# A change to a kernel

A Trainium2 kernel in raw Bass. Each change is traced through the code before it is run; then its result is given, and at the end why.

## The inputs

From the reference program:

~~~python
D_MODEL = 1024
BATCH = 1
SEQ = 512
DEPTH = 2
BLOCK = 128
EPS = 1e-6
HEAD_DIM = 64
SB_HEADS = 8
SW_HEADS = 8
SW_KV_HEADS = 2
SW_GROUP = SW_HEADS // SW_KV_HEADS
WINDOW = 128
SB_WIDTH = SB_HEADS * HEAD_DIM
SW_Q_WIDTH = SW_HEADS * HEAD_DIM
SW_KV_WIDTH = SW_KV_HEADS * HEAD_DIM
EVEN_SPLITS = [SB_WIDTH, SB_WIDTH, SB_WIDTH, SW_Q_WIDTH, SW_KV_WIDTH, SW_KV_WIDTH]
EVEN_IN_WIDTH = sum(EVEN_SPLITS)
EVEN_OUT_WIDTH = SB_WIDTH + SW_Q_WIDTH
REL_BUCKETS = 32
REL_MAX_DIST = 128
MLA_HEADS = 16
MLA_NOPE_DIM = 64
MLA_ROPE_DIM = 32
MLA_V_DIM = 64
MLA_Q_RANK = 384
MLA_KV_RANK = 256
MLA_DOWN_WIDTH = MLA_Q_RANK + MLA_KV_RANK + MLA_ROPE_DIM
ROPE_THETA = 10000.0
FFN_HIDDEN = -(-8 * D_MODEL // (3 * 256)) * 256
N_EVEN = (DEPTH + 1) // 2
N_ODD = DEPTH // 2
F32 = jnp.float32
DEPTH_2 = 1
MIX_DIM = D_MODEL
RWKV_HEADS = 8
RWKV_HEAD_DIM = 64
RWKV_DIM = RWKV_HEADS * RWKV_HEAD_DIM
LORA_W = 64
LORA_A = 64
LORA_G = 128
DIFF_HEADS = 4
DIFF_HEAD_DIM = 64
Q_BLOCK = 128
def setup_inputs(seed=0):
    out = dict(first_inputs(seed))
    for name, value in second_inputs(seed + 1).items():
        if name != "x":
            out[name + "_2"] = value
    return out
def setup_inputs(seed=0):
    import zlib
    import numpy as np
    out = dict(_drawn_inputs(seed))
    spreads = {}
    factors = {'even_sinks': 2.958,
     'mla_q_norm': 8.0,
     'mla_kv_norm': 7.014,
     'k_k_2': 8.0,
     'ln_x_b_2': 5.959,
     'lambda_q1_2': 4.301,
     'lambda_k1_2': 4.157,
     'lambda_q2_2': 5.789,
     'conv_b_2': 3.486}
    for name, (base, spread) in spreads.items():
        noise = np.random.default_rng([zlib.crc32(name.encode()), seed]).standard_normal(out[name].shape)
        drawn = base * np.exp(spread * noise) if base else spread * noise
        out[name] = __import__('jax').numpy.asarray(drawn.astype(out[name].dtype))
    for name, factor in factors.items():
        out[name] = (out[name] * factor).astype(out[name].dtype)
    return out
~~~

## The kernel

This version passes the check below. Parts that the changes do not touch are left out, as marked.

~~~python
from contextlib import ExitStack
import math
import numpy as np
import concourse.bass as bass
from concourse import mybir
F32 = mybir.dt.float32
F32R = mybir.dt.float32r
BF16 = mybir.dt.bfloat16
I32 = mybir.dt.int32
ACT = mybir.ActivationFunctionType
ALU = mybir.AluOpType
AX = mybir.AxisListType
P = 128
SEQ = 512
# ... lines 15 to 24 left out
CH = 64
NCH = SEQ // CH
# ... lines 27 to 29 left out
CONST_COLS = {}
def constants():
# ... lines 32 to 34 left out
    def put(name, a):
        full = np.zeros((P, a.shape[1]), np.float32)
        full[: a.shape[0]] = a
        at = sum(c.shape[1] for c in cols)
# ... lines 39 to 137 left out
def build(nc, d, out, scratch, stages):
# ... lines 139 to 155 left out
    with ExitStack() as ctx:
# ... lines 157 to 161 left out
        bank = [banks[:, 512 * i:512 * (i + 1)] for i in range(8)]
# ... lines 163 to 178 left out
        ARENA = 101 * 256
        with nc.sbuf_tensor("under_arena", [P, ARENA], F32R) as under_arena:
            pass
        arena = sb("arena", [P, ARENA])
        def C(name):
            at, n = CONST_COLS[name]
            return con[:, at:at + n]
        ident = C("ident")
        taken = [0]
        def region(n, *shape):
            a = arena[:, taken[0]:taken[0] + n]
            taken[0] += n
            assert taken[0] <= ARENA, taken[0] * 4
            if len(shape) == 2:
                return a.rearrange("p (a b) -> p a b", b=shape[1])
            if len(shape) == 3:
                return a.rearrange("p (a b c) -> p a b c", b=shape[1], c=shape[2])
            if len(shape) == 4:
                return a.rearrange("p (a b c e) -> p a b c e", b=shape[1], c=shape[2], e=shape[3])
            return a
# ... lines 199 to 325 left out
        rw_vbd = sem("rw_vbd")
        rw_bq = sem("rw_bq")
        rw_al = sem("rw_al")
        rw_a2 = sem("rw_a2")
        pe_link = sem("pe_link")
        rw_am = sem("rw_am")
        rw_turn = sem("rw_turn")
        rw_tok = sem("rw_tok")
# ... lines 334 to 337 left out
        rw_p = sem("rw_p")
        rw_pc = sem("rw_pc")
        rw_u = sem("rw_u")
        rw_uc = sem("rw_uc")
        rw_s = sem("rw_s")
        rw_st = sem("rw_st")
        rw_y = sem("rw_y")
# ... lines 345 to 353 left out
        NS = region(1024, 2, 512)
# ... lines 355 to 366 left out
        base1 = taken[0]
# ... lines 368 to 386 left out
        QL_AT = [sb_at + 1280 + 512 * t for t in range(3)] + [1280]
        SBL_AT = [sb_at + 3072 + 1280 * i for i in range(3)] + [otok_at]
        def sb_tile(n, lower=False):
            at = (qa_at, ka_at)[n // 4] + 512 * (n % 4)
            if lower:
                at = QL_AT[n] if n < 4 else base0 + 512 * (n - 4)
            return slice(at, at + SEQ)
# ... lines 394 to 408 left out
        own_hi, own_lo = (under_arena[:, base1 + UW * i:base1 + UW * (i + 1)] for i in range(2))
        gain_row = arena[:, fin_at:fin_at + D]
        fin = arena[:, fin_at + D:fin_at + D + ST * D].rearrange("p (a n) -> p a n", n=D)
        early_hi, early_lo = (under_arena[:, at:at + 1024].rearrange("p (a b) -> p a b", b=512) for at in early_at)
        taken[0] = base1
# ... lines 414 to 418 left out
        PTm = arena[:, latent_at:latent_at + 4 * 512].rearrange("p (a b) -> p a b", b=512)
# ... lines 420 to 426 left out
        taken[0] = base1
        rr = region(4 * SEQ, 4, SEQ)
        sgw = region(4 * SEQ, 4, SEQ)
        kk = region(4 * SEQ, 4, SEQ)
        vv = region(4 * SEQ, 4, SEQ)
        aa = region(4 * SEQ, 4, SEQ)
        lora1 = region(SEQ)
        decay = region(4 * 4 * NCH, 4, 4, NCH)
        base2 = taken[0]
        qd = region(8 * SEQ, 8, SEQ)
        kd = region(8 * SEQ, 8, SEQ)
        vd = [NTMP[:, 0, :]] + [region(512) for _ in range(3)]
        taken[0] -= 3 * 512
        lamv = posb
        odt = rstd.rearrange("p (a b) -> p a b", b=P)
        KRr, KRk = rr, sgw
        KRrk = arena[:, base1:base1 + 8 * SEQ].rearrange("p (a t s) -> p a t s", a=2, t=4)
        lora0 = NS[:, 1, :]
        cmid, cend, fac, facl = (decay[:, i, :, :] for i in range(4))
        wup = NTMP
        resets = NS[:, 0, :]
        taken[0] = base0
        RT = region(5 * 512, 5, 512)
        sq_acc2, rstd1 = RT[:, 0, :], RT[:, 1, :]
        shift = RT[:, 2:5, :]
        raw_a, raw_b = (w_raw[:, (first["mix_out"] + i) % 2, :] for i in range(2))
        Ak = raw_a.rearrange("p (a b) -> p a b", b=CH)
# ... lines 454 to 456 left out
        Xc = XTs
        otok_d = under_split[:, 6144:8192].rearrange("p (a b) -> p a b", b=512)
        outer = NS.rearrange("p a b -> p (a b)")
        taken[0] = base2
        KV = region(512, 2, 4, CH)
        KKtok = region(512, 2, 4, CH)
        Vc = region(4 * CH, 4, CH)
        Toff = region(4 * BL, 4, BL)
        taken[0] = base2 + 4096
        late_xt = region(2048)
        AR = region(1024, 2, 2, 4 * CH)
        S = region(512, 2, 4, CH)
        XTbd = [x.rearrange("p (a b) -> p a b", b=P) for x in (under_split[:, 4096:6144], late_xt)]
        Pn, U = (NS[:, i, 0:4 * CH].rearrange("p (a b) -> p a b", b=CH) for i in range(2))
        taken[0] = base0
        Aq = region(NCH * 4 * BL, NCH * 4, BL)
        bonus_in = region(4 * CH, 4, CH)
        VAtok = region(1024, 2, 2, 4, CH)
# ... lines 475 to 483 left out
        wneg, wsum, wrinv = (small[:, at:at + 8].rearrange("p (a k) -> p a k", k=2) for at in (90, 106, 188))
# ... lines 485 to 505 left out
        def rwkv_tile(j):
            if j >= 12:
                return (lora0, lora1)[j - 12]
            return (rr, kk, vv)[j // 4][:, j % 4, :]
        c0 = vcol["conv_w_2"]
        def V3(i, c, tap, half):
            at = c0 + 44 * tap + 22 * half + c
            return vec[:, bass.ds(i * 2 + at, 1)]
        def VB(i, c, half):
            at = vcol["conv_b_2"] + 22 * half + c
# ... lines 516 to 590 left out
        def units_read():
# ... lines 592 to 594 left out
            for u, (stage, _) in enumerate(units):
# ... lines 596 to 599 left out
                elif stage.endswith("_down") and ffn_name in hid_base:
# ... lines 601 to 636 left out
        def chunk(n):
            return slice(n * CH, (n + 1) * CH)
        def base_of(h):
# ... lines 640 to 647 stand in the diff
            return x.rearrange("p (a b) -> p a b", a=4)
        def compact(b, at=0):
            return pairs(bank[b][:, at:at + 4 * CH])
        def two_banks(b, at=0):
            both = banks[:, 512 * b:512 * (b + 2)].rearrange("p (e x) -> p e x", e=2)
            return both[:, :, at:at + 2 * CH].rearrange("p e (a d) -> p a e d", a=2)
        def by_pair(x):
            return x.rearrange("p (a e) d -> p a e d", a=2)
        def feature_blocks(x):
            return x.rearrange("p (a b) -> p a b", b=P)
        def token_major(half, t):
# ... lines 659 to 664 stand in the diff
            return bank[6 if c else 7][:, 0:4 * BL]
        inv = nc.dram_tensor("inverse_blocks", (3, P, BL * BL), F32, kind="Internal").ap()
        VAR, GATE = (4, 5), (6, 7)
        CENTRE = (4, 5, 7, 4)
        ABANK = (7, 5, 7, 6)
        PRE = (4, 5, 7, 4, 5, 7, 4, 5)
        TURN_BANK = (0, 1, 0, 1, 6, 7, 0, 1)
        EVEN_OUT = ((0, 7), (2, 2), (1, 7), (3, 2))
# ... lines 673 to 676 left out
        SBOFF = {0: 0, 1: 512, 3: 896, 2: 1024}
# ... lines 678 to 684 left out
        def _(sp):
# ... lines 686 to 734 left out
            while u < NU:
# ... lines 736 to 756 left out
                else:
# ... lines 758 to 760 left out
                    if u == first["mix_out"] + 1:
                        sp.wait_ge(rw_t, NCH)
# ... lines 763 to 775 left out
        def _(pool):
# ... lines 777 to 807 left out
            for s in stages:
# ... lines 809 to 815 left out
                if s == "ffn2":
                    sum_squares("post")
                    at = vcol["ln_ffn_post_2"]
# ... lines 819 to 830 left out
                if s == "mix2":
# ... lines 832 to 841 left out
                    for t in range(4):
# ... lines 843 to 845 left out
                        link(pool.tensor_tensor(kk[:, t, :], kk[:, t, :], RT[:, 3, :], ALU.mult))
                        pool.tensor_tensor(kk[:, t, :], kk[:, t, :], RT[:, 2, :], ALU.mult).then_inc(rw_rk, 1)
# ... lines 848 to 875 left out
                    def bonus(c):
                        if c >= 1:
                            pool.wait_ge(rw_a2, 2 * c)
                        r_k = V("r_k_2", 0, 4).unsqueeze(2).broadcast_to([P, 4, CH])
                        link(pool.tensor_tensor(bonus_in, KRr[:, :, chunk(c)], kk[:, :, chunk(c)], ALU.mult))
                        pool.tensor_tensor(bonus_in, bonus_in, r_k, ALU.mult).then_inc(rw_bq, 1)
                        pool.wait_ge(rw_bq, c + 1)
                    def value_rows(c):
                        if c >= 1:
                            pool.wait_ge(rw_turn, 2 * c - 1)
                        pool.tensor_copy(Vc, vv[:, :, chunk(c)]).then_inc(rw_vbd, 1)
                        pool.wait_ge(rw_vbd, c + 1)
                    def inner_rows(first, last):
                        for h in range(2):
                            m = pool.tensor_copy(Aq[quarter(2 * h), 4 * first:4 * last, :],
                                                 Ak[quarter(2 * h), 4 * first:4 * last, quarter(1)])
                            if h == 0:
                                link(m)
# ... lines 894 to 899 left out
                    inner_rows(1, NCH)
                    pool.wait_ge(rw_al, 2)
                    for c in range(1, NCH):
# ... lines 903 to 905 left out
        def _(act):
# ... lines 907 to 913 left out
            def split(u):
# ... lines 915 to 919 left out
                for to, frm in split_pieces(u, w_raw, w_hi):
                    last = act.activation(to, frm, ACT.Copy)
# ... lines 922 to 930 left out
            def high(name, p):
                k = tile_at(name, p)
                act.wait_ge(*x_ready(name, p))
                act.activation(XH[:, k, :], X[:, k, :], ACT.Copy, scale=gain_of(name, k)).then_inc(norm_hi, 1)
# ... lines 935 to 942 left out
            def up_split():
# ... lines 944 to 946 left out
                act.activation(w_hi[:, u % 2, :], w_raw[:, u % 2, :], ACT.Copy).then_inc(w_hi_ready, 1)
            def turned_kept(k):
                act.wait_ge(turned, 10 + k + 1)
                act.activation(X[:, k, :], bank[TURN_BANK[k]][:, :], ACT.Copy).then_inc(turned_out, 1)
            def own_split(u):
                act.wait_ge(w_loaded[u % 2], 16 * (u // 2 + 1))
                act.wait_ge(gn_out, 4)
                act.wait_ge(rw_yc, NCH)
                act.activation(own_hi, w_raw[:, u % 2, :], ACT.Copy).then_inc(w_hi_ready, 1)
# ... lines 956 to 959 left out
            def attention(name, between=lambda n: None):
                A = ATT[name]
                groups, g0, h0 = A["list"], A["g0"], A["h0"]
                def evacuate(n):
# ... lines 964 to 969 left out
                    act.activation(PTb[:, g % 2, lo:hi], bank[3 + g % 2][:, lo:hi], ACT.Copy).then_inc(at_pt, 1)
# ... lines 971 to 988 left out
            def latent_attention(half):
                A = ATT[f"mla{half}"]
                groups, g0 = A["list"], A["g0"]
                def evacuate(n):
# ... lines 993 to 998 left out
                    act.activation(PTm[:, g % 4, lo:hi], bank[3 + g % 2][:, lo:hi], ACT.Copy).then_inc(at_pt, 1)
                def pair_high(p):
                    act.wait_ge(at_o, g0 + 6 * p + 6)
                    pp = 4 * half + p
                    act.activation(latent_pair(pp)[0], bank[5 + pp % 2][:, :], ACT.Copy).then_inc(ot_hi, 1)
# ... lines 1004 to 1021 left out
            def banded_attention():
                def evacuate(n):
# ... lines 1024 to 1027 left out
                    act.activation(PTw[:, n % 4, 0:2 * P * tiles], bank[n % 2][:, 0:2 * P * tiles],
                                   ACT.Copy).then_inc(wn_pt, 1)
# ... lines 1030 to 1048 left out
            def even_out_high(m):
                t, at = EVEN_OUT[m]
                act.wait_ge(wn_o, 8 if m < 2 else 16)
                act.activation(XH[:, 4 + t, :], bank[at][:, :], ACT.Copy).then_inc(ot_hi, 1)
# ... lines 1053 to 1062 left out
            def query_key_high(n):
                act.wait_ge(lin_free, lin_base["even"] + n + 1)
                act.activation(under_arena[:, sb_tile(n)], arena[:, sb_tile(n, True)], ACT.Copy).then_inc(sb_round, 1)
# ... lines 1066 to 1087 left out
            def out_pair(t):
# ... lines 1089 to 1091 left out
                act.activation(sb_out(t)[0], bank[SBOUT][:, :], ACT.Copy).then_inc(sb_ohi, 1)
# ... lines 1093 to 1107 left out
            def even():
                high("even", 0)
                act.wait_ge(w_first, 16)
                act.activation(w_hi[:, 0, 0:1024], w_raw[:, 0, 0:1024], ACT.Copy).then_inc(w_hi_ready, 1)
# ... lines 1112 to 1114 left out
                act.activation(w_hi[:, 0, 1024:2048], w_raw[:, 0, 1024:2048], ACT.Copy).then_inc(w_hi_ready, 1)
# ... lines 1116 to 1136 left out
            def ffn_hidden_split(s, u0, j):
                for c in range(2):
                    k = 2 * j + c
                    to = XH[:, k % 4, :] if j else early_hi[:, c, :]
                    act.activation(to, hid[:, k, :], ACT.Copy).then_inc(hs_hi, 1)
            def ffn(s):
# ... lines 1143 to 1145 left out
                def up_high(i, last=False):
# ... lines 1147 to 1151 left out
                    act.activation(w_hi[:, (u0 + 1) % 2, :], w_raw[:, (u0 + 1) % 2, :], ACT.Copy).then_inc(w_hi_ready, 1)
                def body(i):
# ... lines 1154 to 1165 left out
                    else:
                        act.wait_ge(w_loaded[u0 % 2], i * 16 + 16 * (u0 // 2 + 2))
                        act.wait_ge(g_ready, i * 2 + (h0 + 2))
                        act.activation(w_hi[:, u0 % 2, :], w_raw[:, u0 % 2, :], ACT.Copy).then_inc(w_hi_ready, 1)
# ... lines 1170 to 1198 left out
                with act.Fori(0, 4) as i:
                    for c in range(2):
# ... lines 1201 to 1203 left out
                        act.activation(w_hi[:, slot, :], w_raw[:, slot, :], ACT.Copy).then_inc(w_hi_ready, 1)
                        for e in range(2):
                            act.activation(XH[:, 2 * c + e:2 * c + e + 1, :],
                                           hid[:, bass.ds(i * 4 + (4 + 2 * c + e), 1), :], ACT.Copy).then_inc(hs_hi, 1)
# ... lines 1208 to 1227 left out
            def mla():
# ... lines 1229 to 1241 left out
                for k in range(3):
                    act.wait_ge(xh_free, xh_freed["mla"] + k + 1)
                    act.activation(XH[:, k, :], cq[:, k, :], ACT.Copy, scale=gain_of("q", k)).then_inc(norm_hi, 1)
                reciprocal_root("q", to=rstd1)
                L += 6
                for half in range(2):
                    for u in tok_units(f"mla_q{half}"):
                        split(u + 1)
                        for t in range(4):
                            h = 4 * (u - first[f"mla_q{half}"]) + t
                            act.wait_ge(lin_ready, L + h + 1)
                            act.activation(qc[0:64, h, :], bank[(L + h) % 4][0:64, :], ACT.Copy).then_inc(lin_act, 1)
# ... lines 1254 to 1256 left out
                        if half == 0 and u == first["mla_q0"]:
                            for i in range(2):
                                act.wait_ge(kv_normed, i + 1)
                                act.wait_ge(xh_free, xh_freed["mla"] + 3 + i + 1)
                                act.activation(XH[:, 3 + i, :], cq[:, 3 + i, :], ACT.Copy).then_inc(norm_hi, 1)
                    L += 8
                    for u in tok_units(f"mla_kv{half}"):
                        split(u + 1)
                        for t in range(4):
                            act.wait_ge(lin_ready, L + t + 1)
                            act.activation(kc[0:64, 2 * t, :], bank[(L + t) % 4][0:64, :], ACT.Copy).then_inc(lin_act, 1)
                    if half == 0:
                        act.wait_ge(krope_ready, 1)
                        act.activation(kc[64:128, :, :], krope[64:128, :].unsqueeze(1).broadcast_to([64, 8, SEQ]),
                                       ACT.Copy).then_inc(krope_spread, 1)
# ... lines 1272 to 1274 left out
            def mix2():
# ... lines 1276 to 1300 left out
                for t in range(4):
# ... lines 1302 to 1305 left out
                    act.activation(aa[:, t, :], bank[PRE[2 * t + 1]][:, :], ACT.Sigmoid,
                                   bias=V("w_iclr0_2", t)).then_inc(rw_sig, 1)
                exp_and_log()
                for t in range(4):
                    if t >= 1:
                        act.wait_ge(rw_keys, t)
                    act.activation(RT[:, 1, :], kk[:, t, :], ACT.Square, scale=V("k_k_2", t)).then_inc(rw_sqs, 1)
                    if t >= 1:
                        act.wait_ge(rw_rk, t)
                    act.activation(RT[:, 3, :], aa[:, t, :], ACT.Identity, scale=V("k_a_2", t),
# ... lines 1316 to 1328 left out
                act.activation(fac[:, :, 0:NCH - 1], facl[:, :, 0:NCH - 1], ACT.Exp, scale=-DS)
                act.wait_ge(rw_rk, 4)
                attention("diff")
                def off_diagonal(c):
                    act.wait_ge(rw_t, c + 1)
                    if c >= 1:
                        act.wait_ge(rw_xx, c)
                    for h in range(2):
                        r = quarter(2 * h + 1)
                        m = act.activation(Toff[r, :, :], pairs(off_block(c)[r, :]), ACT.Copy, scale=-1.0)
                    m.then_inc(rw_tl, 1)
                def values_by_token(c):
                    act.wait_ge(rw_turn, 2 * c + 1)
                    if c >= 2:
                        act.wait_ge(rw_y, c - 1)
                    act.activation(VAtok[:, c % 2, :, :, :].rearrange("p a t d -> p (a t d)"), bank[6][:, :],
# ... lines 1345 to 1357 stand in the diff
                off_diagonal(0)
                for c in range(NCH):
                    act.wait_ge(rw_p, 2 * c + 1)
                    if c >= 1:
                        act.wait_ge(rw_u, c)
                    act.activation(by_pair(Pn), two_banks(0), ACT.Copy, scale=-1.0).then_inc(rw_pc, 1)
# ... lines 1364 to 1381 stand in the diff
                        act.wait_ge(gn_var, t - 1)
                    act.activation(NS[:, t % 2, :], vv[:, t, :], ACT.Square).then_inc(gn_sq, 1)
                def group_rstd(t):
                    act.wait_ge(gn_var, t + 1)
# ... lines 1386 to 1390 left out
                def group_high(t):
                    act.wait_ge(gn_out, t + 1)
                    act.activation(XH[:, t, :], Xi[:, t % 2, :], ACT.Copy).then_inc(gn_hi, 1)
                act.wait_ge(rw_yc, NCH)
# ... lines 1395 to 1416 left out
        def _(dve):
# ... lines 1418 to 1523 left out
            def even_out_low(m):
                t, at = EVEN_OUT[m]
# ... lines 1526 to 1534 left out
            def two_parts(h, piece):
# ... lines 1536 to 1538 left out
                at, to = sp_high[h % 2] + lo, SBL_AT[h % 4] + lo
                link(dve.tensor_copy(under_arena[:, at:at + n], SBL[h % 4][:, lo:lo + n]))
                dve.tensor_tensor(under_arena[:, to:to + n], SBL[h % 4][:, lo:lo + n],
                                  under_arena[:, at:at + n].bitcast(F32), ALU.subtract).then_inc(sb_sp, 1)
# ... lines 1543 to 1571 left out
            def even():
# ... lines 1573 to 1587 left out
                for u in tok_units("even_qkv"):
# ... lines 1589 to 1624 left out
                    if j == 0:
# ... lines 1626 to 1633 left out
                        at = vcol["final_norm"]
                        dve.tensor_scalar(gain1c, vec[:, at:at + KT], 1.0 / 32, None, ALU.mult)
                        at2 = vcol["ln_attn_pre_2"]
                        dve.tensor_tensor(gain12, vec[:, at:at + KT], vec[:, at2:at2 + KT], ALU.mult).then_inc(gains_ready, 1)
# ... lines 1638 to 1966 left out
            def mix2():
# ... lines 1968 to 2011 left out
                def value(j):
                    at = 256 * (j // 4)
# ... lines 2014 to 2103 left out
            def rwkv_chunks():
                incl, strict = (C(n).unsqueeze(1).broadcast_to([P, 4, CH]) for n in ("incl", "strict"))
                def by_keys(c):
                    dve.wait_ge(rw_a2, 2 * c + 1)
                    by_key = pairs(bank[4][:, :])
                    dve.tensor_tensor(KV[:, c % 2, :, :], by_key[:, :, CH:2 * CH], strict, ALU.mult)
                    dve.tensor_tensor(pairs(AR[:, c % 2, 1, :]), by_key[:, :, 0:CH], incl, ALU.mult).then_inc(rw_am, 1)
                def by_rates(c):
                    dve.wait_ge(rw_a2, 2 * c + 2)
                    dve.tensor_tensor(pairs(AR[:, c % 2, 0, :]), compact(5), incl, ALU.mult)
                    y = vv[:, :, chunk(c)]
                    dve.wait_ge(rw_vbd, c + 1)
                    dve.tensor_tensor(y, y, compact(5, 4 * CH), ALU.mult).then_inc(rw_am, 1)
# ... lines 2117 to 2127 left out
                def added(c):
                    dve.wait_ge(rw_y, c + 1)
# ... lines 2130 to 2143 left out
                for c in range(NCH):
                    if c >= 1:
                        added(c - 1)
                    if c + 1 < NCH:
# ... lines 2148 to 2150 left out
                        dve.wait_ge(rw_s, c + 1)
                        if c == 0:
                            dve.tensor_tensor(by_pair(new), two_banks(2), by_pair(rate), ALU.mult).then_inc(rw_st, 1)
# ... lines 2154 to 2160 left out
            def group_norm():
# ... lines 2162 to 2174 left out
                dve.wait_ge(rw_yc, NCH)
# ... lines 2176 to 2187 left out
            dve.tensor_copy(identR[:, :], ident).then_inc(setup_ready, 1)
# ... lines 2189 to 2194 left out
        def _(pe):
# ... lines 2196 to 2456 left out
            def z(t):
# ... lines 2458 to 2460 left out
                for piece, keys in enumerate(((1, 3, 2), (0,))):
                    if t >= 1:
                        pe.wait_ge(sb_w, 4 * t - 1 + piece)
                    for j in keys:
                        bk, c = SBANK[j]
                        for i, (k, q) in enumerate(((kh, qh), (kh, ql), (kl, qh))):
                            for e in range(2):
                                pe.matmul(bank[SBSET[e][bk]][:, c:c + SEQ - P * j], k[side(e), P * j:P * (j + 1)],
                                          q[side(e), P * j:SEQ], start=(j != 3 and i == 0), stop=True,
                                          skip_group_check=True)
# ... lines 2471 to 2476 left out
            def suffix(h):
                for piece, keys in enumerate(((3, 2, 1), (0,))):
                    pe.wait_ge(sb_sp, 2 * h + piece + 1)
                    for j in keys:
                        bk, c = SBANK[j]
                        o = bank[SBSET[h % 2][bk]]
                        for e in range(3, j - 1, -1):
                            n, at = SEQ - P * e, SBOFF[e]
# ... lines 2485 to 2568 left out
                        def part(k, t, i):
                            w, x = ((hi, XH), (hi, XL), (lo, XH))[i]
                            return pe.matmul(bank[t][:, :], w[:, k, P * t:P * (t + 1)], x[:, k, :],
                                             start=(k == 0 and i == 0), stop=(k == KT - 1 and i == 2))
# ... lines 2573 to 2877 left out
            def value_mean(t):
# ... lines 2879 to 2882 left out
                pe.matmul(bank[CENTRE[t]][:, :], C("half_ones"), vv[:, t, :], start=True, stop=True).then_inc(rw_vm, 1)
# ... lines 2884 to 2898 left out
                pe.matmul(bank[7][:, :], C("half_ones"), RT[:, 1, :], start=True, stop=True).then_inc(rw_sum, 1)
            def inner(i):
                if i == 1:
# ... lines 2902 to 2910 stand in the diff
            def fill(n, b=1):
                for _ in range(n):
                    pe.matmul(bank[b][:, :], ident, con[:, 0:512], start=True, stop=True)
# ... lines 2914 to 2986 stand in the diff
                    pe.wait_ge(rw_al, min(c, 1) + 1)
                    if c == 0:
                        pe.wait_ge(inv_back, 128)
                    else:
                        pe.wait_ge(rw_xt, c)
                    for t in range(4):
                        for h in range(2):
                            m = pe.matmul(off_block(c)[quarter(2 * h + 1), part(t, BL)], Aq[quarter(2 * h), 4 * c + t, :],
                                          Xc[quarter(2 * h), 4 * c + t, :], start=True, stop=True)
                    m.then_inc(rw_t, 1)
                def inverse(c):
# ... lines 2998 to 3000 left out
                    for t in range(4):
                        for h in range(2):
                            r = quarter(2 * h + 1)
                            m = pe.matmul(inverse_block(c)[quarter(2 * h), part(t, BL)], Toff[r, t, :], XT(c)[r, t, r],
                                          start=True, stop=True)
                    m.then_inc(rw_xx, 1)
                def diff_out(t):
                    pe.wait_ge(ot_ready, t + 1)
                    for i in range(ST):
                        m = pe.transpose(bank[t][:, P * i:P * (i + 1)], otok_d[:, i, P * t:P * (t + 1)], ident)
                    m.then_inc(ot_turned, 1)
                def diff_kept(t):
# ... lines 3013 to 3147 stand in the diff
                u = first["mix_out"]
                hi, lo = wv(u, 256, KT)
                def gate(t):
                    if t >= 2:
# ... lines 3152 to 3169 left out
                pe.wait_ge(rw_yc, NCH)
# ... lines 3171 to 3189 left out
            for j in range(3):
                m = pe.transpose(bank[0][:, P * j:P * (j + 1)], vrow[:, j, :], ident)
# ... lines 3192 to 3218 left out
~~~

## The check

Each version is built for the chip and then run in the instruction-level simulator with its race detector on. The run must end, and the outputs must be finite and agree with the reference within bounds. A version can fail by a data race, a semaphore race, a deadlock, NaN or inf, wrong values, a read of memory that it has not written, or a refusal by the build. The simulator fills memory that was never written with NaN and refuses most reads of bytes that still belong to an earlier tile. The race detector takes semaphore waits and drains, with what follows from them, as order. Queue order serves between TensorE's matmuls and transposes, except in the row-tile case below; on another engine it does not order a compute instruction's write after an earlier compute instruction's read, whatever the distance. It also counts as data races, when nothing orders them, two engines on one PSUM bank and 32-partition quadrant, reads included; two matmuls from different row tiles of one tiling mode into one bank and quadrant; and two Pool instructions in which different Q7 cores both read or both write the same 16 partitions, the cores being counted from each operand's start partition. A wait on an engine's compute instruction covers its earlier compute instructions. Most reads of SBUF or PSUM bytes last written under another tensor's name are refused, padding included.

## Change 1, to the kernel above

~~~diff
--- before.py
+++ after.py
@@ -640,8 +640,10 @@
             return 64 * (h % 2)
         def side(h):
             return slice(CH * h, CH * (h + 1))
-        def token_side(t, r):
-            return side((r + t) % 2)
+        def token_side(t):
+            return side(t % 2)
+        def token_slot(t, r):
+            return 2 * (t // 2) + r
         def quarter(q):
             return slice(BL * q, BL * (q + 1))
         def pairs(x):
@@ -659,6 +661,8 @@
             return X[:, 4 * half:4 * half + 4, P * t:P * (t + 1)]
         def XT(c):
             return XTbd[c // 4][:, 4 * (c % 4):4 * (c % 4) + 4, :]
+        def turned_keys(c):
+            return pairs(bank[0][:, 4 * CH:8 * CH] if c else bank[3][:, 0:4 * CH])
         def off_block(c):
             return bank[0][:, 4 * BL:8 * BL] if c else bank[7][:, 0:4 * BL]
         def inverse_block(c):
@@ -1345,13 +1349,14 @@
                                    ACT.Copy).then_inc(rw_tok, 1)
                 def keys_by_token(c):
                     act.wait_ge(rw_turn, 2 * c + 2)
-                    act.activation(by_pair(KKtok[:, c % 2, :, :]), two_banks(2, 2 * CH), ACT.Copy).then_inc(rw_tok, 1)
+                    act.activation(KKtok[:, c % 2, :, :], turned_keys(c), ACT.Copy).then_inc(rw_tok, 1)
                 def diff_out(t):
                     act.wait_ge(ot_turned, turn_base["mix2"] + t + 1)
                     act.activation(XH[:, 4 + t, :], bank[t][:, :], ACT.Copy, scale=subg).then_inc(ot_hi, 1)
                 act.wait_ge(sub_sum, 1)
                 link(act.activation(ssd, ssd, ACT.Ln, scale=1.0 / 128, bias=epsb[:, 1:2]))
                 act.activation(ssd, ssd, ACT.Exp, scale=-0.5).then_inc(sub_rstd, 1)
+                keys_by_token(0)
                 values_by_token(0)
                 diff_out(0)
                 diff_out(1)
@@ -1364,18 +1369,15 @@
                     if c == 0:
                         diff_out(2)
                         diff_out(3)
-                    elif c + 1 < NCH:
-                        keys_by_token(c)
                     act.wait_ge(rw_u, c + 1)
                     if c >= 1:
                         act.wait_ge(rw_y, c)
                     act.activation(U, compact(1, 4 * CH), ACT.Copy).then_inc(rw_uc, 1)
-                    if c == 0:
-                        keys_by_token(0)
                     if c == NCH - 1:
                         split(first["mix_out"])
                     if c + 1 < NCH:
                         off_diagonal(c + 1)
+                        keys_by_token(c + 1)
                         values_by_token(c + 1)
                 def group_square(t):
                     if t >= 2:
@@ -2902,9 +2904,9 @@
                     pe.wait_ge(rw_ak, 1)
                 pe.wait_ge(rw_keys, 2 * i + 2)
                 for c in range(NCH):
-                    for t in (2 * i, 2 * i + 1):
-                        for r in range(2):
-                            m = pe.matmul(bank[ABANK[t]][token_side(t, r), chunk(c)], aa[side(r), t, chunk(c)],
+                    for r in range(2):
+                        for t in (2 * i, 2 * i + 1):
+                            m = pe.matmul(bank[ABANK[token_slot(t, r)]][token_side(t), chunk(c)], aa[side(r), t, chunk(c)],
                                           KRk[side(r), t, chunk(c)], start=True, stop=True)
                         if c == NCH - 1:
                             m.then_inc(rw_a, 1)
@@ -2914,73 +2916,73 @@
             def rwkv_chunks():
                 def part(t, n=CH):
                     return slice(n * t, n * (t + 1))
-                def key_rate(c, t):
-                    for r in range(2):
-                        m = pe.matmul(bank[5][token_side(t, r), part(t)], aa[side(r), t, chunk(c)], KRr[side(r), t, chunk(c)],
-                                      start=True, stop=True)
+                def key_rate(c, r):
+                    for t in range(4):
+                        m = pe.matmul(bank[5][token_side(t), part(token_slot(t, r))], aa[side(r), t, chunk(c)],
+                                      KRr[side(r), t, chunk(c)], start=True, stop=True)
                     return m
-                def key_key(c, t):
-                    for r in range(2):
-                        m = pe.matmul(bank[4][token_side(t, r), part(t, P)].rearrange("p (a b) -> p a b", a=2),
-                                      kk[side(r), t, chunk(c)], KRrk[side(r), :, t, chunk(c)], start=True, stop=True)
-                    return m
+                def key_key(c, t, r):
+                    return pe.matmul(bank[4][token_side(t), part(token_slot(t, r), P)].rearrange("p (a b) -> p a b", a=2),
+                                     kk[side(r), t, chunk(c)], KRrk[side(r), :, t, chunk(c)], start=True, stop=True)
                 def bonus():
                     return pe.matmul(bank[5][:, 4 * CH:8 * CH], C("half_ones"), bonus_in, start=True, stop=True)
-                def turn_value(t):
+                def turn_values(c):
+                    for i in range(2):
+                        pe.transpose(bank[6][:, part(i, P)], Vc[:, 2 * i:2 * i + 2, :], ident)
+                    for i in range(2):
+                        m = pe.transpose(bank[6][:, part(2 + i, P)], aa[:, 2 * i:2 * i + 2, chunk(c)], ident)
+                    m.then_inc(rw_turn, 1)
+                def turn_keys(c):
+                    at = 4 * CH if c else 0
+                    for i in range(2):
+                        m = pe.transpose(bank[0 if c else 3][:, at + P * i:at + P * (i + 1)],
+                                         kk[:, 2 * i:2 * i + 2, chunk(c)], ident)
+                    m.then_inc(rw_turn, 1)
+                def from_values(c):
                     for r in range(2):
-                        pe.matmul(bank[6][token_side(t, r), part(t)], Vc[side(r), t, :], ident[side(r), side(r)],
-                                  start=True, stop=True)
-                def turn_rate(c, t):
-                    for r in range(2):
-                        m = pe.matmul(bank[6][token_side(t, r), part(4 + t)], aa[side(r), t, chunk(c)],
-                                      ident[side(r), side(r)], start=True, stop=True)
+                        for t in range(4):
+                            k, n = token_side(t), token_slot(t, r)
+                            m = pe.matmul(bank[r][k, part(t // 2)], KV[k, c % 2, n, :], VAtok[k, c % 2, 0, n, :],
+                                          start=(t < 2), stop=(c == 0), skip_group_check=True)
                     return m
-                def turn_key(c, t):
-                    for r in range(2):
-                        m = pe.matmul(bank[2 + t % 2][token_side(t, r), part(2 + t // 2)], kk[side(r), t, chunk(c)],
-                                      ident[side(r), side(r)], start=True, stop=True)
+                def from_state(c):
+                    for i in range(2):
+                        for t in (2 * i, 2 * i + 1):
+                            for r in range(2):
+                                m = pe.matmul(bank[r][token_side(t), part(i)], KRk[side(r), t, chunk(c)],
+                                              S[side(r), c % 2, t, :], start=False, stop=True, skip_group_check=True)
                     return m
-                def from_values(c, t):
-                    for r in range(2):
-                        k = token_side(t, r)
-                        m = pe.matmul(bank[t % 2][k, part(t // 2)], KV[k, c % 2, t, :], VAtok[k, c % 2, 0, t, :],
-                                      start=(t < 2), stop=(c == 0), skip_group_check=True)
-                    return m
-                def from_state(c, t):
-                    for r in range(2):
-                        m = pe.matmul(bank[t % 2][token_side(t, r), part(t // 2)], KRk[side(r), t, chunk(c)], S[side(r), c % 2, t, :],
-                                      start=False, stop=True, skip_group_check=True)
-                    return m
-                def state_solved(c, t, last=False):
-                    for r in range(2):
-                        k = token_side(t, r)
-                        m = pe.matmul(bank[1][k, part(4 + t)], XT(c)[k, t, k], Pn[k, t, :], start=True, stop=True)
-                    if last:
-                        m.then_inc(rw_u, 1)
-                def state_values(c, t):
-                    for r in range(2):
-                        k = token_side(t, r)
-                        pe.matmul(bank[2 + t % 2][side(r), part(t // 2)], KKtok[k, c % 2, t, :], VAtok[k, c % 2, 0, t, :],
-                                  start=(t < 2), stop=False, skip_group_check=True)
-                def state_update(c, t):
-                    for r in range(2):
-                        k = token_side(t, r)
-                        m = pe.matmul(bank[2 + t % 2][side(r), part(t // 2)], VAtok[k, c % 2, 1, t, :], U[k, t, :],
-                                      start=False, stop=True, skip_group_check=True)
+                def state_solved(c):
+                    for n in range(4):
+                        m = pe.matmul(bank[1][:, part(4 + n)], XT(c)[:, n, :], Pn[:, n, :], start=True, stop=True)
+                    m.then_inc(rw_u, 1)
+                def state_values(c):
+                    for i in range(2):
+                        for t in (2 * i, 2 * i + 1):
+                            for r in range(2):
+                                k, n = token_side(t), token_slot(t, r)
+                                pe.matmul(bank[2 + t % 2][side(r), part(i)], KKtok[k, c % 2, n, :], VAtok[k, c % 2, 0, n, :],
+                                          start=(i == 0), stop=False, skip_group_check=True)
+                def state_update(c):
+                    for i in range(2):
+                        for t in (2 * i, 2 * i + 1):
+                            for r in range(2):
+                                k, n = token_side(t), token_slot(t, r)
+                                m = pe.matmul(bank[2 + t % 2][side(r), part(i)], VAtok[k, c % 2, 1, n, :], U[k, n, :],
+                                              start=False, stop=True, skip_group_check=True)
                     return m
                 def out_values(c, t):
                     for r in range(2):
-                        k = token_side(t, r)
-                        pe.matmul(bank[7][side(r), part(t)], VAtok[k, c % 2, 0, t, :], AR[k, c % 2, 1, part(t)],
+                        k, n = token_side(t), token_slot(t, r)
+                        pe.matmul(bank[7][side(r), part(t)], VAtok[k, c % 2, 0, n, :], AR[k, c % 2, 1, part(n)],
                                   start=(t == 0), stop=False, skip_group_check=True)
-                def out_state(c, t):
-                    for r in range(2):
-                        pe.matmul(bank[7][side(r), part(t)], S[side(r), c % 2, t, :], KRr[side(r), t, chunk(c)],
-                                  start=False, stop=False, skip_group_check=True)
+                def out_state(c, t, r):
+                    pe.matmul(bank[7][side(r), part(t)], S[side(r), c % 2, t, :], KRr[side(r), t, chunk(c)],
+                              start=False, stop=False, skip_group_check=True)
                 def out_update(c, t):
                     for r in range(2):
-                        k = token_side(t, r)
-                        m = pe.matmul(bank[7][side(r), part(t)], U[k, t, :], AR[k, c % 2, 0, part(t)],
+                        k, n = token_side(t), token_slot(t, r)
+                        m = pe.matmul(bank[7][side(r), part(t)], U[k, n, :], AR[k, c % 2, 0, part(n)],
                                       start=False, stop=True, skip_group_check=True)
                     return m
                 def off_diagonal(c):
@@ -3013,135 +3015,107 @@
                     pe.wait_ge(ot_lo, ot_base["mix2"] + t + 1)
                 pe.wait_ge(rw_rk, 4)
                 pe.wait_ge(rw_keys, 4)
-                key_key(0, 0)
-                key_key(0, 2)
-                key_rate(0, 0)
-                key_rate(0, 2).then_inc(pe_link, 1)
+                for t in range(4):
+                    key_key(0, t, 0)
+                key_rate(0, 0).then_inc(pe_link, 1)
                 pe.wait_ge(rw_bq, 1)
                 bonus()
                 pe.wait_ge(pe_link, 1)
-                key_key(0, 1)
-                key_key(0, 3).then_inc(rw_a2, 1)
-                key_rate(0, 1)
-                key_rate(0, 3).then_inc(rw_a2, 1)
+                for t in range(4):
+                    m = key_key(0, t, 1)
+                m.then_inc(rw_a2, 1)
+                key_rate(0, 1).then_inc(rw_a2, 1)
                 pe.wait_ge(rw_vbd, 1)
                 pe.wait_ge(at_on, ATT["diff"]["h0"] + 8)
-                for t in (0, 2):
-                    turn_value(t)
-                    m = turn_rate(0, t)
-                m.then_inc(pe_link, 1)
-                fill(1)
-                pe.wait_ge(pe_link, 2)
-                for t in (1, 3):
-                    turn_value(t)
-                    m = turn_rate(0, t)
-                m.then_inc(rw_turn, 1)
-                fill(1)
+                turn_values(0)
+                turn_keys(0)
+                fill(2)
                 for t in range(4):
+                    if t == 3:
+                        pe.wait_ge(rw_tok, 1)
                     diff_out(t)
                 pe.wait_ge(rw_am, 1)
-                key_key(1, 0)
-                key_key(1, 2)
+                for t in range(4):
+                    key_key(1, t, 1)
                 off_diagonal(0)
-                pe.wait_ge(rw_tok, 1)
+                pe.wait_ge(rw_tok, 2)
                 diff_kept(1)
-                for t in range(4):
-                    m = from_values(0, t)
-                m.then_inc(rw_p, 1)
+                from_values(0).then_inc(rw_p, 1)
                 inverse(0)
                 for c in range(NCH):
                     last = c == NCH - 1
                     if c >= 1:
                         pe.wait_ge(rw_st, c)
                         pe.wait_ge(rw_p, 2 * c)
-                        for t in range(4):
-                            m = from_state(c, t)
-                        m.then_inc(rw_p, 1)
+                        from_state(c).then_inc(rw_p, 1)
+                    for t in range(4):
                         if not last:
-                            for t in range(4):
-                                m = turn_key(c, t)
-                            m.then_inc(rw_turn, 1)
+                            m = key_key(c + 1, t, 0)
+                            if t == 3:
+                                m.then_inc(rw_a2, 1)
+                        if c >= 1:
+                            if t % 2:
+                                m = out_update(c - 1, t)
+                                if t == 3:
+                                    m.then_inc(rw_y, 1)
+                            else:
+                                out_values(c - 1, t + 1)
+                                if c >= 2:
+                                    out_state(c - 1, t, 1)
+                                    out_state(c - 1, t + 1, 1)
                     pe.wait_ge(rw_xt, c + 1)
                     if not last:
                         pe.wait_ge(rw_vbd, c + 2)
-                        pe.wait_ge(rw_tok, 2 * c + 1)
-                    for te in (0, 2):
-                        if not last:
-                            turn_value(te)
-                        if c >= 1:
-                            out_values(c - 1, te + 1)
-                        if not last:
-                            turn_rate(c + 1, te)
-                        if c >= 1:
-                            m = out_update(c - 1, te + 1)
-                    if c >= 1:
-                        m.then_inc(rw_y, 1)
+                        pe.wait_ge(rw_tok, 2 * c + 2)
+                        turn_values(c + 1)
                     if c == 0:
                         fill(1, 7)
                     pe.wait_ge(rw_pc, c + 1)
-                    for te in (0, 2):
-                        state_solved(c, te)
-                        if not last:
-                            m = key_key(c + 1, te + 1)
-                        state_solved(c, te + 1, te == 2)
+                    state_solved(c)
                     if not last:
-                        m.then_inc(rw_a2, 1)
+                        turn_keys(c + 1)
+                        off_diagonal(c + 1)
                     if c == 0:
                         diff_kept(3)
-                        for t in range(4):
-                            m = turn_key(0, t)
-                        m.then_inc(rw_turn, 1)
                     if not last:
-                        off_diagonal(c + 1)
-                        pe.wait_ge(rw_tok, 2 * c + 2)
-                        for t in range(4):
-                            state_values(c, t)
+                        state_values(c)
                     if c >= 1:
                         pe.wait_ge(rw_yc, c)
-                    if not last:
-                        pe.wait_ge(rw_a2, 2 * c + 3)
-                    for te in (0, 2):
-                        out_values(c, te)
-                        if not last:
-                            turn_value(te + 1)
-                            m = turn_rate(c + 1, te + 1)
-                        if c >= 1:
-                            out_state(c, te)
-                            out_state(c, te + 1)
-                    if not last:
-                        m.then_inc(rw_turn, 1)
+                    out_values(c, 0)
+                    out_values(c, 2)
                     pe.wait_ge(rw_uc, c + 1)
                     if not last:
-                        for t in range(4):
-                            m = state_update(c, t)
-                        m.then_inc(rw_s, 1)
+                        state_update(c).then_inc(rw_s, 1)
                     pe.wait_ge(rw_am, 2 * c + 2)
-                    for te in (0, 2):
-                        m = out_update(c, te)
-                        if not last:
-                            key_rate(c + 1, te + 1)
+                    if not last:
+                        key_rate(c + 1, 1)
                     if c + 2 < NCH:
                         pe.wait_ge(rw_am, 2 * c + 3)
-                        key_key(c + 2, 0)
-                        key_key(c + 2, 2)
-                    if not last:
-                        pe.wait_ge(rw_am, 2 * c + 3)
-                        pe.wait_ge(rw_tok, 2 * c + 3)
+                    for t in range(4):
+                        if c + 2 < NCH:
+                            key_key(c + 2, t, 1)
+                        if c >= 1:
+                            out_state(c, t, 0)
+                        if t % 2 == 0:
+                            m = out_update(c, t)
+                    if last:
+                        m.then_inc(pe_link, 1)
+                    else:
+                        pe.wait_ge(rw_tok, 2 * c + 4)
                         inverse(c + 1)
-                        for t in range(4):
-                            m = from_values(c + 1, t)
-                        m.then_inc(rw_p, 1)
+                        from_values(c + 1).then_inc(rw_p, 1)
                         pe.wait_ge(rw_xx, c + 2)
                         key_rate(c + 1, 0)
-                        key_rate(c + 1, 2)
                         pe.wait_ge(rw_bq, c + 2)
                         bonus().then_inc(rw_a2, 1)
-                m.then_inc(pe_link, 1)
                 def last_values():
-                    pe.wait_ge(pe_link, 3)
+                    pe.wait_ge(pe_link, 2)
+                    c = NCH - 1
+                    for t in range(4):
+                        out_state(c, t, 1)
                     for t in (1, 3):
-                        out_values(NCH - 1, t)
-                        m = out_update(NCH - 1, t)
+                        out_values(c, t)
+                        m = out_update(c, t)
                     m.then_inc(rw_y, 1)
                 return last_values
             def group_norm(L, last_values):
~~~

### Trace

1. Hunks in order.
- `token_side(t)`, `token_slot(t, r)`: head (t, r) moves to side t%2, slot 2*(t//2)+r.
- `turned_keys(c)`: bank 3 columns 0:256 for c=0, else bank 0 columns 256:512.
- ACT: `keys_by_token` reads it. `keys_by_token(0)` moves before `values_by_token(0)`, and later `keys_by_token(c + 1)` before `values_by_token(c + 1)` (`rw_turn`, `rw_tok`).
- `inner`: loops r then t, banks `ABANK[slot]`, `rw_a`.
- PE helpers: full-height transposes into banks 6, 3 and 0; `state_solved` over 128 rows; `key_key` and `out_state` split by r.
- PE schedule: new order, some waits dropped, `pe_link` threshold 3 becomes 2.

2. Layout. `turn_values` transposes `Vc[:, 2 * i:2 * i + 2, :]`. The output partition is 64*(t%2)+position and the column is 128i+64r+d, which is side t%2, slot 2i+r. `from_values` uses bank r, part t//2, and `two_banks(0)` with `by_pair` gives slot 2a+e = 2(t//2)+r. State banks stay 2+t%2, so `S` is still indexed by t. The mapping agrees.

3. `inner`: for i=0, slots 0 and 1 go to banks 7 and 5; for i=1, slots 2 and 3 go to banks 7 and 6. `rw_a` rises once per r, two per i as before. Bank 7 receives only r=0, one row tile. Closed.

4. `state_solved` reads `XT(c)[:, n, :]`, all 128x128. Are the cross-side blocks zero? Their writer is in omitted lines. The name `XTbd` and the 128-wide storage fit a zeroed block-diagonal matrix, but nothing printed proves it. This stays a small open risk.

5. `rw_turn`: 2 after the prologue, then 2c+3 from `turn_values(c + 1)` and 2c+4 from `turn_keys(c + 1)`. ACT waits for 2(c+1)+2 and 2(c+1)+1, which match. `rw_tok`: 1 is keys(0), 2 is values(0); in trip c, 2c+3 is keys and 2c+4 is values. Diff_out(3) overwrites bank 3 after `rw_tok` 1. `turn_values(c + 1)` overwrites bank 6 after 2c+2. `from_values(c + 1)` overwrites banks 0 and 1 after 2c+4 and `rw_uc` c+1. ACT reads `two_banks(0)` before `rw_pc` c+1, which precedes `turn_keys` and `off_diagonal`. Closed.

6. `rw_a2`: the prologue gives 2; trip c gives 2c+3 at `key_key(c + 1, 3, 0)` and 2c+4 at `bonus()`. Could `by_keys(c+1)` overwrite `AR[..., 1]` while `out_values(c-1, 1 or 3)` reads it? Both are issued at t=0 and t=2, before the increment, and a wait on an instruction covers earlier ones. `out_update(c-1, 3)` reads `AR[..., 0]`, which `by_rates` rewrites only after 2c+4. Closed.

7. Row tiles, bank 4: key_key with r=0 and r=1 share quadrants. In the prologue `pe_link` 1 separates them. Trip 0's r=0 set follows `inverse(0)`, which needs `Toff`; ACT makes `Toff` after `rw_t` 1, past the r=1 set, though the wait itself is in omitted lines. For later trips `rw_p` >= 2c separates r=1 from r=0, and `rw_am` 2c+3 separates r=0 from the next r=1. Banks 0 and 1: `rw_p` 2c lies between `from_values` and `from_state`. Banks 2 and 3: the row side is t%2, fixed per bank.

8. Bank 7, middle trip c=3. The top part uses row side 1: `out_values(2, 1)`, `out_state(2, ., 1)`, `out_update(2, 1)`, and so on to `rw_y` 3. Then `pe.wait_ge(rw_yc, c)` with 3 orders the row-side-0 group `out_values(3, 0)`, `out_state(3, ., 0)`, `out_update(3, even)`. The next top part follows `rw_p` 8. These alternate safely. `start=(t == 0)` clears both sides first, so odd parts overwrite and then add. `S`, `U` and `VAtok` lifetimes close through `rw_s`, `rw_u` and `rw_y`.

9. Bank 7, last trip c=7. At t=2, `m = out_update(7, 2)`. At t=3 `out_state(c, t, 0)` is issued, from row side 0 into bank 7 side 0, and m is not renewed. `m.then_inc(pe_link, 1)` therefore sits on the earlier matmul. `last_values` waits `pe_link` 2, then `out_values(7, 1)` writes bank 7 side 0 from row side 1. Does the wait cover `out_state(7, 3, 0)`? It does not, being issued after m. The Trainium skill's PSUM page says row tiles may not access one bank together and that software must synchronise them. Unless an omitted wait in `group_norm` helps, this is a PE row-tile race.

10. Dropped wait. Before, each non-last trip had `pe.wait_ge(rw_am, 2 * c + 3)` ahead of `from_values(c + 1)`. Now it survives only under `if c + 2 < NCH`. Trips 0 to 5 wait for 3 to 13. Trip 6 has c+2=8, so no wait for 15. `from_values(7)` reads `KV[k, 1, n, :]`, which DVE writes in `by_keys(7)`, whose second instruction raises `rw_am` to 15.

11. Does another wait in trip 6 cover `by_keys(7)`? It starts only at `rw_a2` 15, raised at the top of PE trip 6. PE then waits, apart from `rw_al` 2, which was met in trip 0 already:
- `rw_xt` 7: in the old PE order this wait stood before the increment that makes `rw_a2` 15. Its producer therefore could not stand behind `by_keys(7)` on the unchanged DVE queue without deadlock.
- `rw_vbd` 8: the same argument, since that wait also preceded it.
- `rw_pc` 7, `rw_uc` 7, `rw_tok` 16: ACT, whose printed waits here are `rw_p`, `rw_u`, `rw_y`, `rw_t`, `rw_xx` and `rw_turn`, all raised by PE.
- `rw_yc` 6: `added(5)`, issued before trip 6's `by_keys(7)`.
- `rw_am` 14: one increment short.
Three lines of `inverse` are omitted. It must wait for `Toff`, an ACT product after `rw_t` 8, and that brings no DVE order. No printed wait orders the DVE write of `KV[:, 1]` before the PE read. `rw_st` 7 comes only in trip 7, too late.

12. Could it hang earlier? PE reaches `rw_y` c and, except in the last trip, `rw_a2` 2c+3 at the top of each trip, before waiting on their consumers, and it raises what ACT's U, off-diagonal, keys and values wait for before it waits for `rw_uc` c+1 or `rw_tok` 2c+4. No cycle appears.

13. Weighing. The missing `rw_am` 15 leaves a cross-engine read-after-write on `KV` at the last chunk on every schedule; the values may still come out right by timing, but the detector counts order only. It is met first. The `pe_link` placement in bank 7 is a second race of the same class. The XT zeros are only a risk. The forecast is a data race.

Verdict before the run: it fails with a data race (chance of passing: 6 in 100).

### Result

The version was refused by the build.

~~~text
AssertionError: matmul: the stationary operand (lhsT) lowers to [[25856, 128], [512, 2], [1, 64]], which must be a [K, M] pattern with exactly one free dimension (got 3 dims including the partition dim); slice or rearrange lhsT so its free dims merge (the compiler back end: "RHS AP can only have one free dimension")
  line 3168, in _: {"even": even, "mla": mla, "mix2": mix2}.get(s, lambda: ffn(s))()
  line 2871, in mix2: last_values = rwkv_chunks()
  line 3030, in rwkv_chunks: turn_values(0)
  line 2933, in turn_values: m = pe.transpose(bank[6][:, part(2 + i, P)], aa[:, 2 * i:2 * i + 2, chunk(c)], ident)
~~~

## Trying a fix

The build refuses the second transpose of `turn_values(0)`. Its data, `aa[:, 2 * i:2 * i + 2, chunk(c)]`, is the stationary operand. Two tiles lie 512 elements apart and only 64 of each are taken, so `[512, 2], [1, 64]` cannot merge. `Vc` is packed at 64 per tile and merges. `turn_keys` slices `kk` the same way and would be refused next. The change set both off. A repair must turn each tile by its own instruction, over all 128 rows, into `side(t % 2)`; that gives the same partitions and columns without a packed copy. The refusal also hid two ordering faults, steps 10 and 9: `rw_am` 15 is not awaited before `from_values(7)`, and `pe_link` sits before `out_state(7, 3, 0)`. Both waits must cover those accesses.

~~~diff
--- before.py
+++ after.py
@@ -2931,11 +2931,14 @@
                         pe.transpose(bank[6][:, part(i, P)], Vc[:, 2 * i:2 * i + 2, :], ident)
                     for i in range(2):
-                        m = pe.transpose(bank[6][:, part(2 + i, P)], aa[:, 2 * i:2 * i + 2, chunk(c)], ident)
+                        for e in range(2):
+                            m = pe.matmul(bank[6][side(e), part(2 + i, P)], aa[:, 2 * i + e, chunk(c)], ident,
+                                          start=True, stop=True)
                     m.then_inc(rw_turn, 1)
                 def turn_keys(c):
                     at = 4 * CH if c else 0
                     for i in range(2):
-                        m = pe.transpose(bank[0 if c else 3][:, at + P * i:at + P * (i + 1)],
-                                         kk[:, 2 * i:2 * i + 2, chunk(c)], ident)
+                        for e in range(2):
+                            m = pe.matmul(bank[0 if c else 3][side(e), at + P * i:at + P * (i + 1)],
+                                          kk[:, 2 * i + e, chunk(c)], ident, start=True, stop=True)
                     m.then_inc(rw_turn, 1)
                 def from_values(c):
@@ -2978,6 +2981,6 @@
                                   start=(t == 0), stop=False, skip_group_check=True)
                 def out_state(c, t, r):
-                    pe.matmul(bank[7][side(r), part(t)], S[side(r), c % 2, t, :], KRr[side(r), t, chunk(c)],
-                              start=False, stop=False, skip_group_check=True)
+                    return pe.matmul(bank[7][side(r), part(t)], S[side(r), c % 2, t, :], KRr[side(r), t, chunk(c)],
+                                     start=False, stop=False, skip_group_check=True)
                 def out_update(c, t):
                     for r in range(2):
@@ -3090,5 +3093,5 @@
                     if not last:
                         key_rate(c + 1, 1)
-                    if c + 2 < NCH:
+                    if not last:
                         pe.wait_ge(rw_am, 2 * c + 3)
                     for t in range(4):
@@ -3096,5 +3099,5 @@
                             key_key(c + 2, t, 1)
                         if c >= 1:
-                            out_state(c, t, 0)
+                            m = out_state(c, t, 0)
                         if t % 2 == 0:
                             m = out_update(c, t)
~~~

Each stationary operand now has one 64-element free dimension, and its 64 by 128 output lands where the readers expect it. All these matmuls use the full rows, so they add no row-tile pair. `rw_am` 15 needs only `rw_a2` 15, raised at the top of trip 6, so no cycle arises. `pe_link` now follows the last row-side-0 matmul. The main risk left is the cross-side zeros of `XT`, whose writer is left out; a pass is more likely than not. Chance of passing: 66 in 100.

The patched version passed the check.

The pass confirms that the build accepts the single-tile matmuls and that step 4's blocks did no harm in the simulator; the patched version was not run on a chip. The patch cures the fault for the check. It gives up the full-height transposes of `aa` and `kk`, with four matmuls for each two. A repair need not take each tile by its own instruction, as the try says: a copy packed at 64 per tile, as `Vc` is, would merge too. The try's "needs only `rw_a2` 15" also leaves something out. The DVE must first pass `added(5)`, which waits for `rw_y` 6, raised by PE at the top of trip 6 too, and the lines where `by_keys(7)` is issued are left out. That the run ended shows no deadlock there. No run tested the `rw_am` and `pe_link` hunks alone. In trip 6 the `rw_am` wait also holds back `out_state` and `out_update`; just before `inverse(c + 1)` would do.

## Why change 1 failed

The deciding rule is the build's own, given in its message: the data of a transpose is a stationary operand, and its free dimensions must merge into one. The removed `turn_rate` and `turn_key` kept to it by taking one t per instruction, as in `aa[side(r), t, chunk(c)]`, so the distance between tiles never entered the operand.

On a chip. The build refuses this version, so no program exists and nothing reaches a chip.

The trace in hindsight. Step 2 missed the fault. Its mapping is right, but it quoted `Vc[:, 2 * i:2 * i + 2, :]`, worked out where each head lands, closed with "The mapping agrees", and never lowered the neighbouring `aa` and `kk` operands. `aa = region(4 * SEQ, 4, SEQ)` beside the accepted `Vc` would have shown the difference.

Step 13's forecast of a data race is false: the build refuses before any race can be detected. The two races of steps 9 to 11 were never run by themselves, since the failing version was not simulated. The patched version orders both places, which agrees with the trace's reading but does not prove it. Step 4's risk did not show: `state_solved` is unchanged in the patched version, and its outputs agreed with the reference.

To carry over. When per-head TensorE operands are widened to take several heads at once, write out the stationary operand's [step, count] pairs: the free dimensions must merge into one, which fails when the step from one tile to the next differs from the length of the contiguous run taken from each. A transpose's data operand counts as stationary here.
